# Four-layer decoder stack of SSD, MLA, gated delta and SSD blocks

A Trainium2 kernel in raw Bass, and a series of changes to it. Each change is traced through the code, then its result is given.

The kernel runs four layers over 256 tokens, with the hidden state `H` kept in SBUF and the mixer output collected in `Y`. The sync engine streams weight tiles into ten ring slots, and the tensor engine waits on `landed[p]`, projects most tiles into `bank[0]` or `bank[1]` and raises `unit_done` with the last matmul of a unit; `load` waits on that count before a slot is refilled. The vector, scalar and GpSimd engines do convolutions, gates, decays, softmax and norms, and named semaphores, most with thresholds computed from the loop index, order the hand-overs. The first turn of most loops is written with integers and the rest is a rolled loop. In the GDN layer the chain of head j - 1 is interleaved into the projections of turn j following `GDN_PLAN`, and per-head decay rows come back from DRAM scratch through `rows_of`.

## The inputs

The reference program's inputs, by name, type and shape:

~~~text
x: float32 [1, 256, 2048]
positions: int32 [1, 256]
ssd_in_w: float32 [2, 2048, 10304]
ssd_conv_w: float32 [2, 4, 6144]
ssd_conv_b: float32 [2, 6144]
ssd_dt_bias: float32 [2, 64]
ssd_a_log: float32 [2, 64]
ssd_d: float32 [2, 64]
ssd_norm_w: float32 [2, 4096]
ssd_out_w: float32 [2, 4096, 2048]
mla_in_w: float32 [1, 2048, 3392]
mla_q_norm_w: float32 [1, 768]
mla_q_up_w: float32 [1, 768, 3072]
mla_kv_norm_w: float32 [1, 512]
mla_kv_up_w: float32 [1, 512, 4096]
mla_out_w: float32 [1, 2048, 2048]
gdn_in_w: float32 [1, 2048, 12352]
gdn_conv_w: float32 [1, 4, 8192]
gdn_a_log: float32 [1, 32]
gdn_dt_bias: float32 [1, 32]
gdn_norm_w: float32 [1, 128]
gdn_out_w: float32 [1, 4096, 2048]
ln_g: float32 [4, 2048]
ln_b: float32 [4, 2048]
~~~

## The kernel

This version passes the check below. Parts that the changes do not touch are left out, as marked.

~~~python
from contextlib import contextmanager, ExitStack
import numpy as np
import concourse.bass as bass
from concourse import mybir
F32 = mybir.dt.float32
I32 = mybir.dt.int32
ALU = mybir.AluOpType
ACT = mybir.ActivationFunctionType
AX = mybir.AxisListType
ds = bass.ds
P = 128
T = 256
D = 2048
KD = D // P
DEPTH = 4
ALPHA = (2.0 * DEPTH) ** 0.25
LN_EPS, RMS_EPS = 1e-5, 1e-6
KINDS = ["ssd", "mla", "gdn", "ssd"]
SSD_IN, SSD_HEADS, SSD_GROUPS = 4096, 64, 8
SSD_R = SSD_HEADS // SSD_GROUPS
SSD_CONV_DIM = SSD_IN + 2 * SSD_GROUPS * P
SSD_COL_X = SSD_IN
SSD_COL_B = SSD_COL_X + SSD_IN
SSD_COL_C = SSD_COL_B + SSD_GROUPS * P
SSD_COL_DT = SSD_COL_C + SSD_GROUPS * P
SSD_XT = SSD_IN // P
SSD_TILES = 10
MLA_H, MLA_QR, MLA_KVR, MLA_ROPE = 16, 768, 512, 64
MLA_QT, MLA_KVT = MLA_QR // P, MLA_KVR // P
MLA_COL_KR = MLA_QR + MLA_KVR
MLA_COL_Z = MLA_COL_KR + MLA_ROPE
MLA_SCALE = (128 + MLA_ROPE) ** -0.5
GDN_HK, GDN_HV = 16, 32
GDN_COL_K, GDN_COL_V, GDN_COL_Z = 2048, 4096, 8192
GDN_COL_B = 12288
GDN_TILES = 6
LEVELS = (2, 4, 8, 16, 32)
SLOTS, SLOT = 10, 2048
NEG = -1.0e30
MAGIC = 1.5 * 2.0 ** 23
TWO_PI_A = 6.28125
TWO_PI_B = float(np.float32(np.round((2 * np.pi - TWO_PI_A) * 2 ** 21) / 2 ** 21))
TWO_PI_C = float(np.float32(2 * np.pi - TWO_PI_A - TWO_PI_B))
CONST = ["ident", "ones", "tri128", "tri64", "blk64", "neg128", "neg64", "negq", "rot",
         "lev1", "lev2", "lev4", "lev8", "lev16", "lev32"]
def constants():
# ... lines 47 to 62 left out
    cols = [np.asarray(m[n], np.float32) for n in CONST] + [np.tile(inv, 4)[:, None]]
    return np.ascontiguousarray(np.concatenate(cols, axis=1).astype(np.float32))
class Count:
    def __init__(self):
        self.n, self.turn, self.step = 0, 0, 0
    def next(self, by=1):
        self.n += by
        return self.n + self.turn * self.step if self.step else self.n
# ... lines 71 to 80 left out
def build(nc, a, layers=range(DEPTH)):
    layers = list(layers)
    with ExitStack() as ctx:
        _program(nc, a, layers, ctx)
def _program(nc, a, layers, ctx):
    def sb(name, shape, dt=F32):
        return ctx.enter_context(nc.sbuf_tensor(name, shape, dt))
    def sem(name):
        return ctx.enter_context(nc.semaphore(name))
    H = sb("H", [P, KD, T])
    Y = sb("Y", [P, 32, T])
# ... lines 92 to 97 left out
    banks = [ctx.enter_context(nc.psum_tensor(f"bank{i}", [P, 512], F32)) for i in range(8)]
    C = {n: cst[:, P * i:P * (i + 1)] for i, n in enumerate(CONST)}
    inv_freq = cst[:, len(CONST) * P:len(CONST) * P + 1]
    ident = C["ident"]
    def carve(*shapes, base=0):
# ... lines 103 to 112 left out
        assert at <= 12400, at
        return out
    def slot(p, k=KD):
        return ring[:, p, :].rearrange("p (k c) -> p k c", k=k)
    bank = [b[:] for b in banks]
    pj = [bank[0][:, 0:T], bank[1][:, 0:T]]
    def as3(ap, a):
        return ap.rearrange("p (a b) -> p a b", a=a)
    landed = [sem(f"landed{p}") for p in range(SLOTS)]
    unit_done = sem("unit_done")
    dve_step, act_step = sem("dve_step"), sem("act_step")
    class Events(dict):
        def __missing__(self, name):
            self[name] = sem(name)
            return self[name]
    E = Events()
    first_unit, layer_no, nth_ssd = {}, {}, {}
    at = 0
    for n, l in enumerate(layers):
        kind = KINDS[l]
        layer_no[l] = n
        nth_ssd[l] = sum(KINDS[x] == "ssd" for x in layers[:n])
        first_unit[l] = at
        at += {"ssd": 1 + SSD_TILES * SSD_GROUPS, "mla": 11 + 16 + 3 * 8, "gdn": 1 + GDN_TILES * GDN_HK}[kind]
        first_unit[l, "out"] = at
        at += 16 if kind == "mla" else 32
    def w_tile(w, col, width=P, k0=0):
        return w.rearrange("(k p) n -> p k n", p=P)[:, k0:k0 + KD, ds(col, width)]
    ssd = {}
    (ssd["conv"], ssd["B"], ssd["C"], ssd["X"], ssd["Z"], ssd["xdt"], ssd["xds"], ssd["btok"], ssd["rows"],
     ssd["D"], ssd["E"], ssd["st"], ssd["YG"], ssd["rstd"], ssd["tok"], ssd["acol"], ssd["dst"]) = carve(
        (2, T), (T,), (T,), (4, T), (4, T), (2, 512), (512,), (P,), (SSD_R, T),
        (2, SSD_R, P), (SSD_R, P), (512,), (4, T), (T,), (4, 64), (2, 64), (64,))
    ssd["SQ"] = ssd["E"].rearrange("p r t -> p (r t)").rearrange("p (a b) -> p a b", a=4)
    dtv = [ssd["YG"][0:64, i, :] for i in range(4)] + [ssd["xdt"][0:64, 0, 0:T], ssd["xdt"][0:64, 0, T:2 * T],
                                                      ssd["xdt"][0:64, 1, 0:T], ssd["xdt"][0:64, 1, T:2 * T]]
    ln = {}
    ln["pre"], ln["sum"], ln["mean"], ln["rstd"], ln["sq"] = carve((KD, T), (T,), (T,), (T,), (2, T))
    xrows = arena[:, 0:2 * D].rearrange("p (c n) -> p c n", c=2)
    prows = Y[:, 0:5, :].rearrange("p a (b c) -> p (a b) c", b=2)
    dskip_rows = Y[:, 5, 0:P].rearrange("p (n h) -> p n h", n=2)
    y_base, yb = {}, 0
    for l in layers:
        y_base[l] = yb
        yb += 32 if KINDS[l] == "ssd" else 0
    PCOL = {}
    for n, l in enumerate((0, 3)):
        for tap in range(4):
            PCOL[l, f"tap{tap}"] = (3 * n + tap // 2) * P + 48 * (tap % 2)
        PCOL[l, "g"], PCOL[l, "b"] = 3 * n * P + 96, 3 * n * P + 112
        PCOL[l, "norm"], PCOL[l, "cb"] = (3 * n + 1) * P + 96, (3 * n + 2) * P
    for tap in range(4):
        PCOL[2, f"tap{tap}"] = (6 + tap // 2) * P + 64 * (tap % 2)
    PCOL[2, "g"], PCOL[2, "b"], PCOL[2, "norm"] = 8 * P, 8 * P + 16, 8 * P + 32
    PCOL[1, "qn"], PCOL[1, "kvn"], PCOL[1, "g"], PCOL[1, "b"] = 9 * P, 9 * P + 6, 9 * P + 10, 9 * P + 26
    PROWS = [128, 128, 48, 128, 128, 48, 128, 128, 33, 42]
    def pcol(l, name, idx):
        flat = params[:].rearrange("p a b -> p (a b)")
        return flat[:, ds(PCOL[l, name] + idx, 1)]
    def rows128(ap):
        return ap.rearrange("(r c) -> r c", c=P)
    PRM_DMAS = []
    for n, l in enumerate((0, 3)):
# ... lines 176 to 188 left out
    N_PRM_DMA = len(PRM_DMAS)
    def column(ap):
        return ap.rearrange("(h o) -> h o", o=1)
    HEAD_DMAS = []
    for n in range(2):
        HEAD_DMAS += [(hd[0:64, 4 * n:4 * n + 1], column(a["ssd_dt_bias"][n])),
                      (hd[0:64, 4 * n + 1:4 * n + 2], column(a["ssd_a_log"][n])),
                      (dskip_rows[:, n, :], a["ssd_d"][n].partition_broadcast(P))]
    HEAD_DMAS += [(hd[32:64, 8:9], column(a["gdn_dt_bias"][0])), (hd[32:64, 9:10], column(a["gdn_a_log"][0])),
                  (posi[:], a["positions"][0].partition_broadcast(P))]
    N_HEAD_DMA = len(HEAD_DMAS)
    def load_ssd(sp, l, load, single, turns_of):
        w, ns = a["ssd_in_w"][l // 3], nth_ssd[l]
        scr = a["scr_ssd"][ns]
        single(9, w_tile(w, SSD_COL_DT, 64))
        def rows_of(g):
            G = g + ns * SSD_GROUPS
            row = g * SSD_R if isinstance(g, int) else sp.snap(g * SSD_R)
            if not (isinstance(G, int) and G == 0):
                sp.wait_ge(unit_done, 1)
                sp.wait_ge(E["diff_ready"], G)
                sp.wait_ge(E["e_exp"], G)
            sp.dma_start(ssd["rows"], scr[ds(row, SSD_R), :].partition_broadcast(P)).then_inc(E["rows_in"], 16)
        def body(g, free):
            cols = [SSD_COL_B + g * P, SSD_COL_C + g * P] + [SSD_COL_X + g * 512 + t * P for t in range(4)] \
                + [g * 512 + t * P for t in range(4)]
            if not isinstance(g, int):
                free[5] = free[6] = sp.snap(free[6])
            for p in range(SSD_TILES):
                load(p, w_tile(w, cols[p] if isinstance(g, int) else sp.snap(cols[p])), free[p])
                if p == 6 and not isinstance(g, int):
                    rows_of(g)
            if isinstance(g, int):
                sp.wait_ge(E["acs_ready"], ns + 1)
                sp.dma_start(scr, dtv[7]).then_inc(E["scr_out"], 16)
                sp.wait_ge(E["scr_out"], 16 * (ns + 1))
                rows_of(0)
        turns_of(body, SSD_TILES, SSD_GROUPS)
    def y_ready_at(l, h):
        if KINDS[l] == "mla":
            return E["o_ready"], 16
        if KINDS[l] == "gdn":
            return E["gy_ready"], 8 * (h + 1) + 1
        return E["y_ready"], y_base[l] + 16 * (h + 1)
    def pe_ssd(pe, l, take, taken, tile, hidden, first_hidden):
        ns = nth_ssd[l]
        S = ssd
        def body(g):
            G = g + ns * SSD_GROUPS
            head = isinstance(g, int)
            def proj(p):
                take(p)
                if p in (0, 1):
                    if not head:
                        pe.wait_ge(E["z_ready"], G * 4)
                    if head and p == 1:
                        pe.wait_ge(E["dt_x"], ns + 1)
                elif p < 8:
                    pe.wait_ge(E["conv_ready"], G * 6 + p - 1)
                else:
                    pe.wait_ge(E["z_ready"], G * 4 + p - 7)
                tile(p, pj[p % 2], hidden)
            proj(0)
            if not head:
                for i in range(4):
                    pe.wait_ge(E["sq_ready"], (G - 1) * 4 + i + 1)
# ... lines 255 to 257 left out
            if head:
                pe.wait_ge(E["dt_a"], ns + 1)
                for j in range(4):
                    src = (dtv[5] if j < 2 else dtv[6])[:, j % 2 * P:(j % 2 + 1) * P]
                    mm = nc.tensor.transpose(bank[2][:, j * 64:(j + 1) * 64], src, ident[0:64, 0:64])
                mm.then_inc(E["dt_t"], 1)
# ... lines 264 to 284 left out
            for c in range(2):
                for t in range(4):
                    mm = nc.tensor.transpose(bank[2 + c][:, t * P:(t + 1) * P], S["X"][:, t, c * P:(c + 1) * P], ident)
                mm.then_inc(E["tx_done"], 1)
            if not head:
                pe.wait_ge(E["rstd_ready"], G)
            nc.tensor.transpose(bank[7][:, 0:P], S["B"][:, 0:P], ident).then_inc(E["bt_done"], 1)
# ... lines 292 to 315 left out
        G = ns * SSD_GROUPS + SSD_GROUPS
# ... lines 317 to 329 left out
    def dve_ssd(dve, l, link, step):
        ns, S = nth_ssd[l], ssd
        U = first_unit[l]
        raw, absx, ex, w1, lnw, dt, da, arow = dtv
        hcol = hd[0:64, 4 * (l // 3):4 * (l // 3) + 3]
        dve.wait_ge(unit_done, U + 1)
        nc.vector.tensor_scalar(raw, pj[1][0:64], hcol[:, 0:1], None, ALU.add).then_inc(E["dt_x"], 1)
        dve.wait_ge(E["dt_exp"], ns + 1)
        nc.vector.tensor_scalar(w1, ex, 1.0, None, ALU.add).then_inc(E["dt_w"], 1)
        dve.wait_ge(E["dt_w"], ns + 1)
        link(nc.vector.tensor_scalar(dt, w1, 1.0, 0.0, ALU.subtract, ALU.is_equal))
# ... lines 341 to 348 left out
        def body(g):
            G = g + ns * SSD_GROUPS
# ... lines 351 to 417 left out
    def dve_norm(dve, l, link, step):
# ... lines 419 to 421 left out
        def body(i):
            for t in range(4):
                dve.wait_ge(unit_done, U + (i * 4 + t + 1) * per)
                nc.vector.scalar_tensor_tensor(out=ln["pre"][:, ds(i * 4 + t, 1), :], in0=H[:, ds(i * 4 + t, 1), :],
                                               scalar=ALPHA, in1=pj[t % 2], op0=ALU.mult, op1=ALU.add
                                               ).then_inc(E["pre_ready"], 1)
                dve.wait_ge(E["pre_ready"], KD * n + i * 4 + t + 1)
                link(nc.vector.tensor_tensor(ln["sum"], ln["sum"], ln["pre"][:, ds(i * 4 + t, 1), :], ALU.add))
        with rolled(dve, 0, 4, [(step, 4)]) as i:
            body(i)
        nc.vector.tensor_scalar(ln["sum"], ln["sum"], 1.0 / D, None, ALU.mult).then_inc(E["sum_ready"], 1)
        dve.wait_ge(E["mean_done"], n + 1)
        for k in range(KD):
# ... lines 435 to 441 left out
    def act_rstd(act, link, dst, src, scale, eps):
        link(nc.scalar.activation(dst, src, ACT.Ln, bias=eps, scale=scale))
        return nc.scalar.activation(dst, dst, ACT.Exp, scale=-0.5)
    def act_ssd(act, l, link, astep):
        ns, S = nth_ssd[l], ssd
        U = first_unit[l]
# ... lines 448 to 453 left out
        def body(g):
            G = g + ns * SSD_GROUPS
# ... lines 456 to 460 left out
            def z_of(i):
                act.wait_ge(unit_done, U + 2 + g * SSD_TILES + 6 + i)
                nc.scalar.activation(S["Z"][:, i, :], pj[i % 2], ACT.Silu).then_inc(E["z_ready"], 1)
# ... lines 464 to 495 left out
        G = (ns + 1) * SSD_GROUPS
# ... lines 497 to 512 left out
    (mla["qkv"], mla["sq"], mla["rs"], mla["kr0"], mla["kr"], mla["cos"], mla["sin"], mla["rt"], mla["kT"], mla["qn"],
     mla["qr0"], mla["qr"], mla["V"], mla["S"], mla["mask"], mla["pT"], mla["mx"], mla["acc"]) = carve(
        (10, T), (10, T), (2, T), (T,), (T,), (T,), (T,), (2, T), (2, T), (2, T),
        (T,), (T,), (2, T), (2, 384), (384,), (2, 384), (16,), (16,))
    def load_mla(sp, l, load, single, turns_of):
        w = a["mla_in_w"][0]
        for p in range(MLA_QT + MLA_KVT):
            single(p, w_tile(w, p * P))
        single(9, w_tile(w, MLA_COL_KR, 64))
        sp.dma_start(slot(9)[:, :, 64:128], w_tile(w, MLA_COL_KR, 64)).then_inc(E["kr_twice"], 16)
        turns_of(lambda i, free: [load(p, w_tile(w, MLA_COL_Z + p * P + i * 4 * P if isinstance(i, int) else
                                                 sp.snap(MLA_COL_Z + p * P + i * 4 * P)), free[p]) for p in range(4)], 4, 4)
        qw = a["mla_q_up_w"][0].rearrange("(k p) n -> p k n", p=P)
        kvw = a["mla_kv_up_w"][0].rearrange("(k p) n -> p k n", p=P)
        def body(i, free):
            for e in range(2):
                c = (2 * i + e) * 192
                load(4 + e, qw[:, :, ds(c if isinstance(i, int) else sp.snap(c), 192)], free[e],
                     dst=ring[:, 4 + e, 0:MLA_QT * 192].rearrange("p (k c) -> p k c", k=MLA_QT))
            c = i * 512
            load(6, kvw[:, :, ds(c if isinstance(i, int) else sp.snap(c), 512)], free[2],
                 dst=ring[:, 6, :].rearrange("p (k c) -> p k c", k=MLA_KVT))
        turns_of(body, 3, MLA_H // 2, base=4)
    def pe_mla(pe, l, take, taken, tile, hidden, first_hidden):
        M = mla
        fh = first_hidden(l)
        for p in range(10):
            take(p)
            if p >= 2:
                pe.wait_ge(E["qkv_raw"], p - 1)
            tile(p, pj[p % 2], hidden, waits=fh if p == 0 else None)
        take(9)
        pe.wait_ge(E["kr_twice"], 16)
# ... lines 546 to 627 left out
    def dve_mla(dve, l, link, step):
        M = mla
        U = first_unit[l]
# ... lines 631 to 636 left out
        for dst, quarter in ((M["sin"], 0.0), (M["cos"], 0.25)):
# ... lines 638 to 642 left out
            link(nc.vector.tensor_scalar(dst, dst, 2 * np.pi * quarter, 3.1415925, ALU.add, ALU.min))
            nc.vector.tensor_scalar(dst, dst, -3.1415925, None, ALU.max).then_inc(E["trig_arg"], 1)
        nc.vector.tensor_copy(M["mask"][:, 0:P], C["negq"]).then_inc(E["mask_ready"], 1)
        nc.vector.memset(M["mask"][:, P:T], 0.0).then_inc(E["mask_ready"], 1)
# ... lines 647 to 652 left out
        def rotary(dst, x, rot):
            link(nc.vector.tensor_tensor(M["rt"][:, 0, :], rot, M["sin"], ALU.mult))
            link(nc.vector.tensor_tensor(M["rt"][:, 1, :], x, M["cos"], ALU.mult))
            return nc.vector.tensor_tensor(dst, M["rt"][:, 0, :], M["rt"][:, 1, :], ALU.add)
# ... lines 657 to 670 left out
        def body(h):
            for e in range(2):
                dve.wait_ge(E["up_done"], h * 2 + e + 1)
                nc.vector.tensor_copy(M["kT"][:, e, :], pj[e]).then_inc(E["kt_ready"], 1)
            dve.wait_ge(E["rot_done"], h + 1)
            rotary(M["qr"], M["qr0"], bank[4][:, T:2 * T]).then_inc(E["qr_ready"], 1)
            if not isinstance(h, int):
                gate(h - 1)
            for e in range(2):
                mx = M["mx"][:, 4 * e:4 * e + 2]
                dve.wait_ge(E["sc_done"], h * 2 + e + 1)
                link(nc.vector.tensor_tensor(M["S"][:, e, :], bank[6 + e][:, 0:384], M["mask"], ALU.add))
                link(nc.vector.tensor_reduce(mx[:, 0:1], M["S"][:, e, 0:P], AX.X, ALU.max))
                link(nc.vector.tensor_reduce(mx[:, 1:2], M["S"][:, e, P:384], AX.X, ALU.max))
                nc.vector.tensor_scalar(M["mx"][:, 4 * e + 2:4 * e + 4], mx, -MLA_SCALE, None, ALU.mult
                                        ).then_inc(E["sc_max"], 1)
            for e in range(2):
                dve.wait_ge(E["p_exp"], h * 2 + e + 1)
                link(nc.vector.reciprocal(M["acc"][:, 4 * e + 2:4 * e + 4], M["acc"][:, 4 * e:4 * e + 2]))
                link(nc.vector.tensor_scalar(M["S"][:, e, 0:P], M["S"][:, e, 0:P], M["acc"][:, 4 * e + 2:4 * e + 3], None,
                                             ALU.mult))
                nc.vector.tensor_scalar(M["S"][:, e, P:384], M["S"][:, e, P:384], M["acc"][:, 4 * e + 3:4 * e + 4], None,
                                        ALU.mult).then_inc(E["p_ready"], 1)
# ... lines 694 to 697 left out
    def act_mla(act, l, link, astep):
        M = mla
        U = first_unit[l]
# ... lines 701 to 721 left out
        def body(h):
            for e in range(2):
                act.wait_ge(unit_done, U2 + h * 3 + e + 1)
                nc.scalar.activation(M["qn"][:, e, :], bank[2 + e][:, 0:T], ACT.Copy).then_inc(E["qn_ready"], 1)
            nc.scalar.activation(M["qr0"], bank[4][:, 0:T], ACT.Copy).then_inc(E["qr_raw"], 1)
            if not isinstance(h, int):
                probs_t(h - 1)
            act.wait_ge(unit_done, U2 + h * 3 + 3)
            nc.scalar.activation(M["V"], as3(bank[5], 2), ACT.Copy).then_inc(E["v_ready"], 1)
            for e in range(2):
                act.wait_ge(E["sc_max"], h * 2 + e + 1)
                link(nc.scalar.activation(M["S"][:, e, 0:P], M["S"][:, e, 0:P], ACT.Exp, scale=MLA_SCALE,
                                          bias=M["mx"][:, 4 * e + 2:4 * e + 3], accum_out=M["acc"][:, 4 * e:4 * e + 1]))
                nc.scalar.activation(M["S"][:, e, P:384], M["S"][:, e, P:384], ACT.Exp, scale=MLA_SCALE,
                                     bias=M["mx"][:, 4 * e + 3:4 * e + 4], accum_out=M["acc"][:, 4 * e + 1:4 * e + 2]
                                     ).then_inc(E["p_exp"], 1)
# ... lines 738 to 752 left out
    GDN_PLAN = {0: "grams", 1: "turns", 4: "inv0", 15: "wu", 16: "out0", 23: "norm"}
# ... lines 754 to 757 left out
    STATS_AT = 10
    def load_gdn(sp, l, load, single, turns_of):
        w, scr = a["gdn_in_w"][0], a["scr_gdn"]
        single(7, w_tile(w, GDN_COL_B, 64))
        def rows_of(j):
            row = 2 * j if isinstance(j, int) else sp.snap(2 * j)
            if not (isinstance(j, int) and j == 0):
                sp.wait_ge(unit_done, 1)
                sp.wait_ge(E["rows_used"], j)
                sp.wait_ge(E["eg_ready"], j)
            for half in range(2):
                r = row + half * GDN_HV
                sp.dma_start(gdn["rows"][:, 2 * half:2 * half + 2, :], scr[ds(r, 2), :].partition_broadcast(P)
                             ).then_inc(E["grows_in"], 16)
        def body(j, free):
            cols = [j * P, GDN_COL_K + j * P, GDN_COL_V + j * T, GDN_COL_V + P + j * T, GDN_COL_Z + j * T,
                    GDN_COL_Z + P + j * T]
            for p in range(GDN_TILES):
                load(p, w_tile(w, cols[p] if isinstance(j, int) else sp.snap(cols[p])), free[p])
            if isinstance(j, int):
                sp.wait_ge(E["gscr_ready"], 1)
                sp.dma_start(scr[0:32, :], gba[4][0:32]).then_inc(E["gscr_out"], 16)
                sp.dma_start(scr[32:64, :], gba[5][0:32]).then_inc(E["gscr_out"], 16)
                sp.wait_ge(E["gscr_out"], 32)
            rows_of(j)
        turns_of(body, GDN_TILES, GDN_HK)
    def pe_gdn(pe, l, take, taken, tile, hidden, first_hidden):
        S = gdn
        def halves(c):
            return c // 2, slice(64 * (c % 2), 64 * (c % 2) + 64)
        def chain(name, j):
            n = int(name[-1]) if name[-1].isdigit() else 0
            step = name.rstrip("0123456789")
            b2, b3, b4, b5, b6, b7 = (as3(bank[i], 4) for i in range(2, 8))
            if step == "grams":
                pe.wait_ge(E["nrm_ready"], 2 * (j + 1))
                for c in range(2):
                    cc = slice(c * P, (c + 1) * P)
                    nc.tensor.matmul(b2[:, c, :], S["qkn"][:, 1, cc], S["qkn"][:, 1, cc], start=True, stop=True)
                    mm = nc.tensor.matmul(b2[:, 2 + c, :], S["qkn"][:, 1, cc], S["qkn"][:, 0, cc], start=True, stop=True)
                mm.then_inc(E["kk_done"], 1)
            if step == "turns":
                pe.wait_ge(E["gy_ready"], j + 1)
                for c in range(2):
                    mm = nc.tensor.transpose(b3[:, c, :], S["qkn"][:, 1, c * P:(c + 1) * P], ident)
                mm.then_inc(E["kt_done"], 1)
                pe.wait_ge(E["gconv_silu"], 4 * (j + 1))
                for e in range(2):
                    for c in range(2):
                        mm = nc.tensor.transpose(b4[:, 2 * e + c, :], S["v"][:, e, c * P:(c + 1) * P], ident)
                mm.then_inc(E["vt_done"], 1)
            if step == "inv":
                pe.wait_ge(E["u_ready"], 6 * j + 1)
                for x in range(4):
                    mm = nc.tensor.transpose(b5[:, x, :], S["U"][:, x, :], ident)
                mm.then_inc(E["t0_done"], 1)
            if step == "left":
                pe.wait_ge(E["t_ready"], 5 * j + n + 1)
# ... lines 816 to 835 left out
                for x in range(4):
                    mm = nc.tensor.matmul(b6[:, x, :], S["U"][:, x, :], S["vb"][:, x, :], start=True, stop=True)
                mm.then_inc(E["uv_done"], 1)
            if step == "new":
                c, h = halves(n)
                pe.wait_ge(E["s_ready"], 6 * j + 2 * n)
                for e in range(2):
                    mm = nc.tensor.matmul(b7[h, e, :], S["wT"][:, 2 * e + c, h], S["S"][:, e, :], start=True, stop=True)
                mm.then_inc(E["ws_done"], 1)
            if step == "out":
                c, h = halves(n)
                pe.wait_ge(E["vn_ready"], 4 * j + n + 1)
                if n == 0:
                    pe.wait_ge(E["qdec_ready"], 2 * (j + 1))
                    pe.wait_ge(E["kdec_ready"], j + 1)
                if n < 3:
                    for e in range(2):
                        mm = nc.tensor.matmul(b4[:, e, :], S["kdec"][h, 2 * e + c, :], S["vn"][h, e, :], start=True, stop=True)
                    mm.then_inc(E["ds_done"], 1)
                for e in range(2):
                    o = bank[3][:, e * T + n * 64:e * T + n * 64 + 64]
                    if n:
                        nc.tensor.matmul(o, S["S"][:, e, :], S["qdec"][:, e, n * 64:n * 64 + 64], start=True, stop=False)
                    mm = nc.tensor.matmul(o, S["vn"][h, e, :], S["D"][h, 2 * e + c, h], start=n == 0, stop=True)
                mm.then_inc(E["os_done"], 1)
            if step == "norm":
                pe.wait_ge(E["osq_ready"], j + 1)
                nc.tensor.matmul(bank[7], C["ones"], S["osq"].rearrange("p e t -> p (e t)"), start=True, stop=True
                                 ).then_inc(E["ostat_done"], 1)
        def body(j):
            first = isinstance(j, int)
            for q in range(4 * GDN_TILES):
                p = q // 4
                if not first and q in GDN_PLAN:
                    chain(GDN_PLAN[q], j - 1)
                if q == STATS_AT:
                    pe.wait_ge(E["sqk_ready"], 2 * (j + 1))
                    nc.tensor.matmul(bank[2], C["ones"], S["sqk"].rearrange("p e t -> p (e t)"), start=True, stop=True
                                     ).then_inc(E["nstat_done"], 1)
                if q % 4 == 0:
                    take(p)
                    if p < 2:
                        if first:
                            if p == 1:
                                pe.wait_ge(E["ba_raw"], 1)
                        else:
                            pe.wait_ge(E["gz_ready"], 2 * j - 1 + p)
                    elif p < 6:
                        pe.wait_ge(E["gconv_ready"], 4 * j + p - 1)
                for k in range(4 * (q % 4), 4 * (q % 4) + 4):
                    mm = nc.tensor.matmul(pj[p % 2], slot(p)[:, k, :], hidden(k), start=k == 0, stop=k == KD - 1)
                if q % 4 == 3:
                    mm.then_inc(unit_done, 1)
                if first and q == 7:
                    pe.wait_ge(E["ba_ready"], 1)
                    for c in range(2):
                        mm = nc.tensor.transpose(bank[2][:, c * 64:(c + 1) * 64], gba[5][:, c * P:(c + 1) * P],
                                                 ident[0:64, 0:64])
                    mm.then_inc(E["ba_t"], 1)
                if first and q == 13:
                    pe.wait_ge(E["ba_tok"], 1)
                    for c in range(2):
                        nc.tensor.matmul(bank[5][0:32, c * P:(c + 1) * P], S["tok"][:, c, 32:64], C["tri64"],
                                         start=True, stop=True)
                    nc.tensor.matmul(bank[6][:, 0:64], C["tri64"], S["tok"][:, :, 32:64], start=True, stop=True)
                    nc.tensor.matmul(bank[6][:, 64:128], C["blk64"], S["tok"][:, :, 32:64], start=True, stop=True
                                     ).then_inc(E["gc_done"], 1)
        take(7)
        tile(7, pj[1][0:64], hidden, width=64, waits=first_hidden(l))
        body(0)
        with rolled(pe, 1, GDN_HK, [(taken[p], 16) for p in range(GDN_TILES)]) as j:
            body(j)
        for q in sorted(GDN_PLAN):
            chain(GDN_PLAN[q], GDN_HK - 1)
    def per_token(ap):
        return ap.broadcast_to([P, 2, P])
    def dve_gdn(dve, l, link, step):
        S = gdn
        U = first_unit[l]
        flat = lambda ap: ap.rearrange("p x l -> p (x l)")
        if layer_no[l]:
            dve.wait_ge(E["h_ready"], KD * layer_no[l])
        raw, ab, ex, w1, sig, bg = gba
        lnw = S["osq"][0:64, 0, :]
        da, dt = S["ors"][0:64, 0, :], S["ors"][0:64, 1, :]
        sg = S["osq"][0:32, 1, :]
        nc.vector.memset(hd[:, 15:16], 0.0).then_inc(E["gy_ready"], 1)
        dve.wait_ge(unit_done, U + 1)
        nc.vector.tensor_scalar(raw, pj[1][0:64], hd[0:64, 8:9], None, ALU.add).then_inc(E["ba_raw"], 1)
        dve.wait_ge(E["ba_exp"], 1)
        nc.vector.tensor_scalar(w1, ex, 1.0, None, ALU.add).then_inc(E["ba_w"], 1)
        dve.wait_ge(E["ba_w"], 1)
        link(nc.vector.tensor_scalar(dt, w1, 1.0, 0.0, ALU.subtract, ALU.is_equal))
        link(nc.vector.scalar_tensor_tensor(out=da, in0=w1, scalar=-1.0, in1=dt, op0=ALU.add, op1=ALU.add))
        link(nc.vector.reciprocal(da, da))
        link(nc.vector.tensor_tensor(da, da, ex, ALU.mult))
        dve.wait_ge(E["ba_ln"], 1)
        link(nc.vector.tensor_tensor(dt, dt, lnw, ALU.add))
        link(nc.vector.tensor_tensor(da, da, dt, ALU.mult))
        link(nc.vector.scalar_tensor_tensor(out=dt, in0=raw, scalar=0.0, in1=da, op0=ALU.max, op1=ALU.add))
        link(nc.vector.tensor_scalar(bg[32:64], dt[32:64], hd[32:64, 10:11], -1.0, ALU.mult, ALU.mult))
        dve.wait_ge(E["ba_sig"], 1)
        link(nc.vector.tensor_scalar(sg, sg, 1.0, None, ALU.add))
        nc.vector.reciprocal(bg[0:32], sg).then_inc(E["ba_ready"], 1)
        def respond(name, j):
            n = int(name[-1]) if name[-1].isdigit() else 0
            kind = name.rstrip("0123456789")
            b2, b3, b4, b5, b6, b7 = (as3(bank[i], 4) for i in range(2, 8))
# ... lines 944 to 967 left out
            if kind == "turns":
                dve.wait_ge(E["kt_done"], j + 1)
                for e in range(2):
                    for c in range(2):
                        ins = nc.vector.tensor_scalar(S["kbe"][:, 2 * e + c, :], b3[:, c, :],
                                                      S["sc"][:, 0, c, ds(2 * j + e, 1)], None, ALU.mult)
                ins.then_inc(E["kbe_ready"], 1)
                for e in range(2):
                    for c in range(2):
                        ins = nc.vector.tensor_scalar(S["kdec"][:, 2 * e + c, :], b3[:, c, :],
                                                      S["sc"][:, 1, c, ds(2 * j + e, 1)], None, ALU.mult)
                ins.then_inc(E["kdec_ready"], 1)
                dve.wait_ge(E["vt_done"], j + 1)
# ... lines 981 to 1025 left out
            if kind == "norm":
                dve.wait_ge(E["ors_ready"], j + 1)
                link(nc.vector.scalar_tensor_tensor(out=flat(S["osq"]), in0=bank[3], scalar=pcol(l, "norm", 0),
                                                    in1=flat(S["ors"]), op0=ALU.mult, op1=ALU.mult))
                dve.wait_ge(E["gz_ready"], 2 * (j + 1))
                yy = Y[:, ds(2 * j, 2), :]
                nc.vector.tensor_tensor(yy, S["osq"], yy, ALU.mult).then_inc(E["gy_ready"], 1)
        def body(j):
            first = isinstance(j, int)
            for q in range(4 * GDN_TILES):
                if not first and q in GDN_PLAN:
                    respond(GDN_PLAN[q], j - 1)
                if q == STATS_AT:
                    dve.wait_ge(E["rs_ready"], j + 1)
                    nc.vector.scalar_tensor_tensor(out=S["qkn"][:, 0, :], in0=S["qk"][:, 0, :], scalar=P ** -0.5,
                                                   in1=S["rs"][:, 0, :], op0=ALU.mult, op1=ALU.mult
                                                   ).then_inc(E["nrm_ready"], 1)
                    nc.vector.tensor_tensor(S["qkn"][:, 1, :], S["qk"][:, 1, :], S["rs"][:, 1, :], ALU.mult
                                            ).then_inc(E["nrm_ready"], 1)
                if first and q == 7:
                    dve.wait_ge(E["ba_t"], 1)
                    nc.vector.tensor_copy(S["tok"], as3(bank[2][:, 0:P], 2)).then_inc(E["ba_tok"], 1)
                if first and q == 13:
                    dve.wait_ge(E["gc_done"], 1)
                    link(nc.vector.tensor_copy(S["gcol"], as3(bank[6][:, 0:64], 2)))
                    nc.vector.tensor_tensor(S["sc"][:, 1], as3(bank[6][:, 64:128], 2), S["gcol"], ALU.subtract
                                            ).then_inc(E["gsc_pre"], 1)
                    nc.vector.tensor_copy(gba[4][0:32], bank[5][0:32, 0:T]).then_inc(E["gscr_ready"], 1)
                    dve.wait_ge(E["gsc_exp"], 2)
                    link(nc.vector.tensor_tensor(S["sc"][:, 0], S["sc"][:, 0], S["tok"][:, :, 0:32], ALU.mult))
                if q % 4 == 0 and 4 <= q <= 16:
                    p = q // 4 - 1
                    dve.wait_ge(unit_done, U + 2 + j * GDN_TILES + p)
                    if not (first and p < 2):
                        dve.wait_ge(E["gconv_silu"], 4 * j + p - 1)
                    tile_no = [j, GDN_HK + j, 2 * GDN_HK + 2 * j, 2 * GDN_HK + 2 * j + 1][p]
                    conv(dve, link, pj[p % 2], S["conv"][:, p % 2, :], l, tile_no).then_inc(E["gconv_ready"], 1)
# ... lines 1063 to 1067 left out
    def act_gdn(act, l, link, astep):
        S = gdn
        U = first_unit[l]
# ... lines 1071 to 1079 left out
        def respond(name, j):
# ... lines 1081 to 1085 left out
            if name == "norm":
                act.wait_ge(E["os_done"], 4 * (j + 1))
                nc.scalar.activation(flat(S["osq"]), bank[3], ACT.Square).then_inc(E["osq_ready"], 1)
                act.wait_ge(E["ostat_done"], j + 1)
                act_rstd(act, link, flat(S["ors"]), bank[7], 1.0 / P, RMS_EPS).then_inc(E["ors_ready"], 1)
        def body(j):
            first = isinstance(j, int)
            for q in range(4 * GDN_TILES + 1):
                if not first and q in GDN_PLAN:
                    respond(GDN_PLAN[q], j - 1)
                if q == STATS_AT:
                    act.wait_ge(E["nstat_done"], j + 1)
                    act_rstd(act, link, flat(S["rs"]), bank[2], 1.0, RMS_EPS).then_inc(E["rs_ready"], 1)
                if first and q == 14:
                    act.wait_ge(E["gsc_pre"], 1)
                    nc.scalar.activation(S["sc"][:, 0], S["gcol"], ACT.Exp).then_inc(E["gsc_exp"], 1)
                    nc.scalar.activation(S["sc"][:, 1], S["sc"][:, 1], ACT.Exp).then_inc(E["gsc_exp"], 1)
                if q % 4 == 0 and 4 <= q <= 16:
                    p = q // 4 - 1
                    act.wait_ge(E["gconv_ready"], 4 * j + p + 1)
                    if p == 2 and not first:
                        act.wait_ge(E["vt_done"], j)
                    dst = S["qk"][:, p, :] if p < 2 else S["v"][:, p - 2, :]
                    nc.scalar.activation(dst, S["conv"][:, p % 2, :], ACT.Silu).then_inc(E["gconv_silu"], 1)
                    if p < 2:
                        act.wait_ge(E["gconv_silu"], 4 * j + p + 1)
                        nc.scalar.activation(S["sqk"][:, p, :], dst, ACT.Square).then_inc(E["sqk_ready"], 1)
                if q in (20, 24):
                    e = (q - 20) // 4
                    act.wait_ge(unit_done, U + 2 + j * GDN_TILES + 4 + e)
                    nc.scalar.activation(Y[:, ds(2 * j + e, 1), :], pj[e], ACT.Silu).then_inc(E["gz_ready"], 1)
        body(0)
        with rolled(act, 1, GDN_HK, [(astep, 2)]) as j:
            body(j)
        respond("grams", GDN_HK - 1)
        respond("norm", GDN_HK - 1)
    def pool_gdn(pool, l):
        with pool.Fori(0, GDN_HK) as j:
            for n, b in enumerate(LEVELS):
                if n == 0:
                    pool.wait_ge(E["u_ready"], 6 * j + 1)
                by = C[f"lev{b}"].rearrange("p (o l) -> p o l", o=1).broadcast_to([P, 4, P])
                nc.gpsimd.tensor_tensor(gdn["lev"][:, n], gdn["A"], by, ALU.mult).then_inc(E["lev_ready"], 1)
    block = ctx.enter_context(nc.Block())
    @block.sync
    def _(sp):
        last = [0] * SLOTS
        units = [0]
        def load(p, src, free, dst=None):
            if not (isinstance(free, int) and free == 0):
                if not isinstance(free, int):
                    sp.wait_ge(unit_done, 1)
                sp.wait_ge(unit_done, free)
            sp.dma_start(slot(p)[:, :, 0:src.shape[2]] if dst is None else dst, src).then_inc(landed[p], 16)
        def single(p, src, dst=None):
            load(p, src, last[p], dst)
            units[0] += 1
            last[p] = units[0]
        def turns_of(body, n, turns, base=0):
            u0 = units[0]
            body(0, list(last[base:base + n]))
            with sp.Fori(1, turns) as i:
                body(i, [(i - 1) * n + (u0 + p + 1) for p in range(n)])
            for p in range(n):
                last[base + p] = u0 + (turns - 1) * n + p + 1
            units[0] += n * turns
        def load_out(w, kt):
            per = kt // KD
            def body(i, free):
                for t in range(4):
                    col = i * 512 + t * P
                    for h in range(per):
                        col = col if isinstance(i, int) else sp.snap(i * 512 + t * P)
                        load(t * per + h, w_tile(w, col, k0=h * KD), free[t * per + h])
            turns_of(body, 4 * per, 4)
        sp.dma_start(cst[:], a["consts"]).then_inc(E["consts_in"], 16)
        for c in range(2):
            sp.dma_start(xrows[:, c, :], a["x"][0, c * P:(c + 1) * P, :]).then_inc(E["x_in"], 16)
        for l in layers:
            if KINDS[l] == "ssd":
                load_ssd(sp, l, load, single, turns_of)
                load_out(a["ssd_out_w"][l // 3], 32)
            if KINDS[l] == "mla":
                load_mla(sp, l, load, single, turns_of)
                load_out(a["mla_out_w"][0], 16)
            if KINDS[l] == "gdn":
                load_gdn(sp, l, load, single, turns_of)
                last[8] = last[9] = units[0] + 2
                load_out(a["gdn_out_w"][0], 32)
# ... lines 1175 to 1179 left out
    def _(pe):
        taken = [Count() for _ in range(SLOTS)]
        def take(p):
            pe.wait_ge(landed[p], taken[p].next(16))
        def tile(p, dst, rhs, width=P, start=True, stop=True, waits=None, out_of=None):
            for k in range(KD):
                if waits is not None:
                    waits(k)
                mm = nc.tensor.matmul(dst, slot(p)[:, k, 0:width], rhs(k), start=start and k == 0,
                                      stop=stop and k == KD - 1)
            mm.then_inc(unit_done, 1)
        def hidden(k):
            return H[:, k, :]
        def first_hidden(l):
            n = layer_no[l]
            return (lambda k: pe.wait_ge(E["h_ready"], KD * (n - 1) + k + 1)) if n else None
        def out_and_norm(l, kt):
            per = kt // KD
            n = layer_no[l]
            def body(i):
                for t in range(4):
                    if t >= 2 or not isinstance(i, int):
                        pe.wait_ge(E["pre_ready"], KD * n + i * 4 + t - 1)
                    for h in range(per):
                        take(t * per + h)
                        if isinstance(i, int) and t == 0:
                            pe.wait_ge(*y_ready_at(l, h))
                        tile(t * per + h, pj[t % 2], lambda k: Y[:, h * KD + k, :], start=h == 0, stop=h == per - 1)
# ... lines 1208 to 1252 left out
    def _(dve):
        step = Count()
        def link(ins):
            ins.then_inc(dve_step, 1)
            dve.wait_ge(dve_step, step.next())
        nc.vector.memset(hd[0:32, 8:9], 0.0).then_inc(E["zero_ready"], 1)
        dve.wait_ge(E["heads_in"], 16 * N_HEAD_DMA)
        for n in range(2):
# ... lines 1261 to 1286 left out
        def link(ins):
            ins.then_inc(act_step, 1)
            act.wait_ge(act_step, astep.next())
# ... lines 1290 to 1307 left out
    def _(pool):
        for l in layers:
            if KINDS[l] == "ssd":
                ns = nth_ssd[l]
                with pool.Fori(0, SSD_GROUPS) as g:
                    G = g + ns * SSD_GROUPS
                    pool.wait_ge(E["e_exp"], G + 1)
                    pool.wait_ge(E["conv_silu"], G * 6 + 2)
                    by = ssd["C"][:, P:T].rearrange("p (o l) -> p o l", o=1).broadcast_to([P, SSD_R, P])
                    nc.gpsimd.tensor_tensor(ssd["E"], ssd["E"], by, ALU.mult).then_inc(E["cdec_ready"], 1)
            if KINDS[l] == "gdn":
                pool_gdn(pool, l)
_INS = ["x", "positions", "ssd_in_w", "ssd_conv_w", "ssd_conv_b", "ssd_dt_bias", "ssd_a_log", "ssd_d", "ssd_norm_w",
        "ssd_out_w", "mla_in_w", "mla_q_norm_w", "mla_q_up_w", "mla_kv_norm_w", "mla_kv_up_w", "mla_out_w",
        "gdn_in_w", "gdn_conv_w", "gdn_a_log", "gdn_dt_bias", "gdn_norm_w", "gdn_out_w", "ln_g", "ln_b"]
def scratch(nc):
    return {"scr_ssd": nc.dram_tensor("scr_ssd", (2, SSD_HEADS, T), F32).ap(),
            "scr_gdn": nc.dram_tensor("scr_gdn", (2 * GDN_HV, T), F32).ap()}
def kernel(**inputs):
# ... lines 1327 to 1330 left out
    for name in _INS + ["consts"]:
        array = constants() if name == "consts" else np.ascontiguousarray(inputs[name])
        arrays[f"in_{name}"] = array
        args[name] = nc.dram_tensor(f"in_{name}", array.shape, mybir.dt.from_np(array.dtype), kind="ExternalInput").ap()
    args["out"] = nc.dram_tensor("out", (1, T, D), F32, kind="ExternalOutput").ap()
# ... lines 1336 to 1340 left out
~~~

## The check

Each version is built for the chip and then run in the instruction-level simulator with its race detector on. The run must end, and the outputs must be finite and agree with the reference within bounds. A version can fail by a data race (a PSUM bank conflict among them), a semaphore race, a deadlock, NaN or inf, wrong values, a read of memory that it has not written, or a refusal by the build. The simulator fills memory that was never written with NaN and refuses most reads of bytes that still belong to an earlier tile.

## Change 1, to the kernel above

~~~diff
--- before.py
+++ after.py
@@ -154,7 +154,7 @@
     y_base, yb = {}, 0
     for l in layers:
         y_base[l] = yb
-        yb += 32 if KINDS[l] == "ssd" else 0
+        yb += 16 if KINDS[l] == "mla" else 32
     PCOL = {}
     for n, l in enumerate((0, 3)):
         for tap in range(4):
@@ -212,11 +212,9 @@
         def body(g, free):
             cols = [SSD_COL_B + g * P, SSD_COL_C + g * P] + [SSD_COL_X + g * 512 + t * P for t in range(4)] \
                 + [g * 512 + t * P for t in range(4)]
-            if not isinstance(g, int):
-                free[5] = free[6] = sp.snap(free[6])
             for p in range(SSD_TILES):
-                load(p, w_tile(w, cols[p] if isinstance(g, int) else sp.snap(cols[p])), free[p])
-                if p == 6 and not isinstance(g, int):
+                load(p, w_tile(w, sp.snap(cols[p]) if not isinstance(g, int) else cols[p]), free[p])
+                if p == 5 and not isinstance(g, int):
                     rows_of(g)
             if isinstance(g, int):
                 sp.wait_ge(E["acs_ready"], ns + 1)
@@ -228,7 +226,7 @@
         if KINDS[l] == "mla":
             return E["o_ready"], 16
         if KINDS[l] == "gdn":
-            return E["gy_ready"], 8 * (h + 1) + 1
+            return E["gy_ready"], 8 * (h + 1)
         return E["y_ready"], y_base[l] + 16 * (h + 1)
     def pe_ssd(pe, l, take, taken, tile, hidden, first_hidden):
         ns = nth_ssd[l]
@@ -779,8 +777,8 @@
                 sp.dma_start(scr[0:32, :], gba[4][0:32]).then_inc(E["gscr_out"], 16)
                 sp.dma_start(scr[32:64, :], gba[5][0:32]).then_inc(E["gscr_out"], 16)
                 sp.wait_ge(E["gscr_out"], 32)
-            rows_of(j)
         turns_of(body, GDN_TILES, GDN_HK)
+        rows_of(GDN_HK - 1)
     def pe_gdn(pe, l, take, taken, tile, hidden, first_hidden):
         S = gdn
         def halves(c):
@@ -797,7 +795,7 @@
                     mm = nc.tensor.matmul(b2[:, 2 + c, :], S["qkn"][:, 1, cc], S["qkn"][:, 0, cc], start=True, stop=True)
                 mm.then_inc(E["kk_done"], 1)
             if step == "turns":
-                pe.wait_ge(E["gy_ready"], j + 1)
+                pe.wait_ge(E["gy_ready"], j)
                 for c in range(2):
                     mm = nc.tensor.transpose(b3[:, c, :], S["qkn"][:, 1, c * P:(c + 1) * P], ident)
                 mm.then_inc(E["kt_done"], 1)
~~~

The change counts all layers in y_base, drops the shared free[5]/free[6] wait and moves the SSD rows_of to p == 5, lowers two gy_ready thresholds by one, and replaces the per-head GDN rows_of(j) with one call after the loop. Two things are to be checked: whether gdn["rows"] is loaded for every head, and whether gy_ready >= j implies that head j-1's norm has finished reading bank[3].

`gdn["rows"]` is written only by the DMAs of `rows_of`, and one call is left, after `turns_of`. Its rows carry the running sums from `gba[4]` and the gates from `gba[5]`. The tensor engine works head 0's chain inside `body(1)`: at q == 4, "inv0" waits with `pe.wait_ge(E["u_ready"], 6 * j + 1)`, here 1. The steps that raise `u_ready`, in lines left out, use head 0's rows, which never come, so the count stays 0 and slot 1's unit of turn 1 (q == 4 to 7) is never issued. In turn i = 2 the sync queue loads slot 0, then waits for that very unit, `unit_done` at u0 + 8. It never leaves the loop for `rows_of(GDN_HK - 1)`, so the circle is closed.

The memset on `hd[:, 15:16]` still raises `gy_ready` once, so the count is 1 plus the finished heads. A threshold of j covers only heads 0 to j - 2, and `bank[3]` is unordered against head j - 1's norm. That first matters for head 1, in `body(2)`, which is never reached. `y_base[3]`, grown from 32 to 80 although only SSD layers use `y_ready`, lies later still.

Verdict: it deadlocks.

Result: the version deadlocked.

~~~text
DeadlockException: Deadlock detected!
simulate(): machine quiescent with 20 timeline(s) still parked — deadlock:
  core 0 I-2835: parked on DeviceAcquire { device: Engine { engine: PE, component: WAIT_STAGE }, role: OTHER, parts: DeviceParts { mask: 65535, mode: 0 } }
  core 0 I-2835: parked on SemWait { wait: SyncWait { sync_type: semaphore, id: 196, ant_name: Some("u_ready"), wait_mode: sem_ge_reg, wait_value: None, wait_reg: Some("PE_tmp_2832") }, receive_overhead_ns: 29 }
  core 0 I-2836: parked on DeviceAcquire { device: Engine { engine: PE, component: WAIT_STAGE }, role: OTHER, parts: DeviceParts { mask: 65535, mode: 0 } }
  core 0 I-2837: parked on DeviceAcquire { device: Engine { engine: PE, component: WAIT_STAGE }, role: OTHER, parts: DeviceParts { mask: 65535, mode: 0 } }
[cut]
~~~

## Change 2, to the kernel above

~~~diff
--- before.py
+++ after.py
@@ -212,11 +212,9 @@
         def body(g, free):
             cols = [SSD_COL_B + g * P, SSD_COL_C + g * P] + [SSD_COL_X + g * 512 + t * P for t in range(4)] \
                 + [g * 512 + t * P for t in range(4)]
-            if not isinstance(g, int):
-                free[5] = free[6] = sp.snap(free[6])
             for p in range(SSD_TILES):
-                load(p, w_tile(w, cols[p] if isinstance(g, int) else sp.snap(cols[p])), free[p])
-                if p == 6 and not isinstance(g, int):
+                load(p, w_tile(w, sp.snap(cols[p]) if not isinstance(g, int) else cols[p]), free[p])
+                if p == 5 and not isinstance(g, int):
                     rows_of(g)
             if isinstance(g, int):
                 sp.wait_ge(E["acs_ready"], ns + 1)
@@ -228,7 +226,7 @@
         if KINDS[l] == "mla":
             return E["o_ready"], 16
         if KINDS[l] == "gdn":
-            return E["gy_ready"], 8 * (h + 1) + 1
+            return E["gy_ready"], 8 * (h + 1)
         return E["y_ready"], y_base[l] + 16 * (h + 1)
     def pe_ssd(pe, l, take, taken, tile, hidden, first_hidden):
         ns = nth_ssd[l]
@@ -774,13 +772,15 @@
                     GDN_COL_Z + P + j * T]
             for p in range(GDN_TILES):
                 load(p, w_tile(w, cols[p] if isinstance(j, int) else sp.snap(cols[p])), free[p])
+                if p == 0 and not isinstance(j, int):
+                    rows_of(j - 1)
             if isinstance(j, int):
                 sp.wait_ge(E["gscr_ready"], 1)
                 sp.dma_start(scr[0:32, :], gba[4][0:32]).then_inc(E["gscr_out"], 16)
                 sp.dma_start(scr[32:64, :], gba[5][0:32]).then_inc(E["gscr_out"], 16)
                 sp.wait_ge(E["gscr_out"], 32)
-            rows_of(j)
         turns_of(body, GDN_TILES, GDN_HK)
+        rows_of(GDN_HK - 1)
     def pe_gdn(pe, l, take, taken, tile, hidden, first_hidden):
         S = gdn
         def halves(c):
@@ -797,7 +797,7 @@
                     mm = nc.tensor.matmul(b2[:, 2 + c, :], S["qkn"][:, 1, cc], S["qkn"][:, 0, cc], start=True, stop=True)
                 mm.then_inc(E["kk_done"], 1)
             if step == "turns":
-                pe.wait_ge(E["gy_ready"], j + 1)
+                pe.wait_ge(E["gy_ready"], j)
                 for c in range(2):
                     mm = nc.tensor.transpose(b3[:, c, :], S["qkn"][:, 1, c * P:(c + 1) * P], ident)
                 mm.then_inc(E["kt_done"], 1)
@@ -919,7 +919,6 @@
         lnw = S["osq"][0:64, 0, :]
         da, dt = S["ors"][0:64, 0, :], S["ors"][0:64, 1, :]
         sg = S["osq"][0:32, 1, :]
-        nc.vector.memset(hd[:, 15:16], 0.0).then_inc(E["gy_ready"], 1)
         dve.wait_ge(unit_done, U + 1)
         nc.vector.tensor_scalar(raw, pj[1][0:64], hd[0:64, 8:9], None, ALU.add).then_inc(E["ba_raw"], 1)
         dve.wait_ge(E["ba_exp"], 1)
@@ -1134,6 +1133,7 @@
         def load(p, src, free, dst=None):
             if not (isinstance(free, int) and free == 0):
                 if not isinstance(free, int):
+                    free = sp.snap(free)
                     sp.wait_ge(unit_done, 1)
                 sp.wait_ge(unit_done, free)
             sp.dma_start(slot(p)[:, :, 0:src.shape[2]] if dst is None else dst, src).then_inc(landed[p], 16)
~~~

The change issues each GDN head's rows_of one turn later, moves the SSD rows_of to p == 5, removes the gy_ready memset with its extra count, and snaps free in load. Two things are to be checked: whether the waits in rows_of(j - 1) can be met by work not needing later sync-queue loads, and whether gy_ready >= j orders bank[3]'s transposes after head j-1's norm.

In rolled turn j the sync queue loads slot 0, then `rows_of(j - 1)` waits for `rows_used` and `eg_ready` at j - 1, that is heads 0 to j - 2. Head j - 2's chain runs inside `body(j - 1)`, whose six loads were all issued in the previous sync turn. Head j - 1's chain runs in `body(j)`, after these rows. Turns 1 to 15 serve heads 0 to 14, and the call after the loop serves head 15. Head 0's read follows the `gscr_out` wait at 32. So no wait needs a load behind it. In the SSD layer `rows_of(g)` likewise waits only for earlier groups.

DVE's norm raises `gy_ready` once per head. Its read of `bank[3]` is joined by `link` before that, and its `ors_ready` wait follows the scalar engine's Square on the same bank. With the memset gone, j counts mean heads 0 to j - 1. The Trainium skill's page "PSUM — Partial Sum Buffer" demands such a guard per bank. `y_ready_at` asks 8 and 16, eight heads of two tiles per half.

Verdict: it passes the check.

Result: the version passed the check.

## Change 3, on top of change 2

~~~diff
--- before.py
+++ after.py
@@ -212,9 +212,11 @@
         def body(g, free):
             cols = [SSD_COL_B + g * P, SSD_COL_C + g * P] + [SSD_COL_X + g * 512 + t * P for t in range(4)] \
                 + [g * 512 + t * P for t in range(4)]
+            if not isinstance(g, int):
+                free[5] = free[6] = sp.snap(free[6])
             for p in range(SSD_TILES):
-                load(p, w_tile(w, sp.snap(cols[p]) if not isinstance(g, int) else cols[p]), free[p])
-                if p == 5 and not isinstance(g, int):
+                load(p, w_tile(w, cols[p] if isinstance(g, int) else sp.snap(cols[p])), free[p])
+                if p == 6 and not isinstance(g, int):
                     rows_of(g)
             if isinstance(g, int):
                 sp.wait_ge(E["acs_ready"], ns + 1)
@@ -1133,7 +1135,6 @@
         def load(p, src, free, dst=None):
             if not (isinstance(free, int) and free == 0):
                 if not isinstance(free, int):
-                    free = sp.snap(free)
                     sp.wait_ge(unit_done, 1)
                 sp.wait_ge(unit_done, free)
             sp.dma_start(slot(p)[:, :, 0:src.shape[2]] if dst is None else dst, src).then_inc(landed[p], 16)
~~~

The change restores the shared snapped free[5]/free[6] wait in load_ssd, moves rows_of(g) back after slot 6's load, and removes the snap of free in load. Two things are to be checked: whether the shared free[6] value covers the last matmul read of slot 5 and is reached before that load is needed, and whether load's unsnapped free gives each wait_ge the current turn's count.

Slot 5 is last read by unit p = 5 of turn g - 1, whose count is (g - 1) * 10 + u0 + 6. The shared value `free[6]` is (g - 1) * 10 + u0 + 7, one unit later. `tile` puts `unit_done` on a unit's last matmul, and the Trainium skill's page "TensorE: Matmul & The Clock Gate" states that matmuls complete in program order, so the higher count includes slot 5's reads. Unit 6 of turn g - 1 uses a tile loaded in that turn, before the sync queue came to turn g, and it precedes every unit of turn g. The wait in front of `load(5)` therefore depends on nothing behind it. `rows_of(g)`, now after slot 6, still waits on `diff_ready` and `e_exp` at G, which concern earlier groups.

`turns_of` builds `(i - 1) * n + (u0 + p + 1)` from the loop index inside the loop body. The wait lowers it there, so each turn computes it anew: u0 + p + 1 at i = 1, ten higher per SSD turn, six higher per GDN turn. That is the unit that last read slot p, and `sp.wait_ge(unit_done, 1)` still stands before it.

Verdict: it passes the check.

Result: the version passed the check.

## Change 4, to the kernel above

~~~diff
--- before.py
+++ after.py
@@ -848,6 +848,7 @@
                 if n == 0:
                     pe.wait_ge(E["qdec_ready"], 2 * (j + 1))
                     pe.wait_ge(E["kdec_ready"], j + 1)
+                    pe.wait_ge(E["ors_ready"], j) if not (isinstance(j, int) and j == 0) else None
                 if n < 3:
                     for e in range(2):
                         mm = nc.tensor.matmul(b4[:, e, :], S["kdec"][h, 2 * e + c, :], S["vn"][h, e, :], start=True, stop=True)
~~~

The change adds a tensor-engine wait on ors_ready >= j before the first out step of each GDN head, except when j is the integer 0. Two things are to be checked: whether ors_ready can reach j without anything the tensor engine issues after this wait, and whether the threshold j matches the number of norm steps completed by then, on the first rolled turn and for GDN_HK - 1.

`ors_ready` rises once per head, on the last activation of `respond("norm", j)`. For head j - 1 that step needs `os_done` at 4 * j and `ostat_done` at j. The tensor engine issues both inside `body(j)`, with "norm" at q == 23, while "out0" of head j stands at q == 16 of `body(j + 1)`. In addition "turns" of head j, at q == 1 of that same body, waits for `gy_ready` at j + 1, the memset's one plus j heads. DVE raises `gy_ready` for head j - 1 only after its own wait on `ors_ready` at j. So the new wait's count already stands when the tensor engine arrives, and nothing behind the wait is needed.

`body(0)` calls no chain. The first rolled turn passes j - 1, an expression of value 0, so the wait is emitted with threshold 0 and holds. In rolled turn t the threshold is t - 1, and heads 0 to t - 2 have been normed, which is t - 1 counts. After the loop the integer 15 meets the 15 counts of heads 0 to 14. The added wait never blocks, and the rest is untouched.

Verdict: it passes the check.

Result: the version passed the check.

## Change 5, on top of change 2

~~~diff
--- before.py
+++ after.py
@@ -1133,7 +1133,6 @@
         def load(p, src, free, dst=None):
             if not (isinstance(free, int) and free == 0):
                 if not isinstance(free, int):
-                    free = sp.snap(free)
                     sp.wait_ge(unit_done, 1)
                 sp.wait_ge(unit_done, free)
             sp.dma_start(slot(p)[:, :, 0:src.shape[2]] if dst is None else dst, src).then_inc(landed[p], 16)
~~~

The change removes sp.snap(free) from load, so the second unit_done wait of a rolled turn takes the expression built in turns_of directly. Two things are to be checked: whether every unsnapped free expression, those of load_ssd's ten slots included, can be lowered within the sync engine's registers, and whether each wait still holds its load until the slot's previous matmuls are done.

In a rolled turn `load` emits one instruction that reads `free` after the change, `sp.wait_ge(unit_done, free)`, so a lowered expression is needed only until that wait. Each is the loop index times n plus a constant, and nothing carries from slot to slot. A rolled SSD turn keeps ten snaps of `cols[p]` and one of the row, where the version it starts from added ten for `free`. All ten SSD slots now go the same way as the six GDN slots and the eight of `load_out`: an expression of the loop index, lowered at its own wait. The edit takes snaps away and adds none.

For slot p of turn g the expression is (g - 1) * 10 + u0 + p + 1, the number of the unit that read slot p one turn before. It stands inside the loop body and is computed again each turn from the current index. `tile` raises `unit_done` on the last of a unit's 16 matmuls, and the Trainium skill's page "TensorE: Matmul & The Clock Gate" has matmuls finish in program order. When the count is reached, all reads of the slot are over, and the DMA issues only after the wait.

Verdict: it passes the check.

Result: the version passed the check.
